# A change to a kernel

A Trainium2 kernel in Tile. Each change is traced through the code before it is run; then its result is given, and at the end why.

## The inputs

From the reference program:

~~~python
D_MODEL = 1024
BATCH = 1
SEQ = 2048
DEPTH = 1
DEC_BATCH = 1
DEC_SEQ = 2048
PAST_LEN = 128
HEAD_DIM = 64
N_HEADS = 8
N_KV_HEADS = 2
Q_PER_KV = N_HEADS // N_KV_HEADS
ATTN_WIDTH = N_HEADS * HEAD_DIM
KV_WIDTH = N_KV_HEADS * HEAD_DIM
N_FGROUPS = 8
FGROUP_DIM = 64
F_WIDTH = N_FGROUPS * FGROUP_DIM
MIX_WIDTH = ATTN_WIDTH + F_WIDTH
IN_WIDTH = ATTN_WIDTH + 2 * KV_WIDTH + ATTN_WIDTH + F_WIDTH + F_WIDTH
PLE_DIM = 256
GRID_W = 64
Q_BLOCK = 128
ROPE_THETA = 10000.0
EPS = 1e-6
kernel_name = "hybrid_gqa_fnet_encoder"
_drawn_inputs = setup_inputs
def setup_inputs(seed: int = 0) -> dict:
    key = jax.random.key(seed)
    ks = jax.random.split(key, 16)
    f32 = jnp.float32
    nrm = lambda k, shape, s: jax.random.normal(k, shape, f32) * s
    return {
        "x_prompt": nrm(ks[0], (BATCH, SEQ, D_MODEL), 1.0),
        "x_sample": nrm(ks[1], (DEC_BATCH, DEC_SEQ, D_MODEL), 1.0),
        "p_prompt": nrm(ks[2], (DEPTH, BATCH, SEQ, PLE_DIM), 1.0),
        "p_sample": nrm(ks[3], (DEPTH, DEC_BATCH, DEC_SEQ, PLE_DIM), 1.0),
        "g_norm": 1.0 + nrm(ks[4], (DEPTH, D_MODEL), 0.02),
        "w_in": nrm(ks[5], (DEPTH, D_MODEL, IN_WIDTH), D_MODEL ** -0.5),
        "g_q": 1.0 + nrm(ks[6], (DEPTH, HEAD_DIM), 0.02),
        "g_k": 1.0 + nrm(ks[7], (DEPTH, HEAD_DIM), 0.02),
        "w_fmix": nrm(ks[8], (DEPTH, N_FGROUPS, FGROUP_DIM, FGROUP_DIM), FGROUP_DIM ** -0.5),
        "w_out": nrm(ks[9], (DEPTH, MIX_WIDTH, D_MODEL), MIX_WIDTH ** -0.5),
        "g_ple": 1.0 + nrm(ks[10], (DEPTH, D_MODEL), 0.02),
        "w_ple_gate": nrm(ks[11], (DEPTH, D_MODEL, D_MODEL), D_MODEL ** -0.5),
        "w_ple": nrm(ks[12], (DEPTH, PLE_DIM, D_MODEL), PLE_DIM ** -0.5),
        "g_final": 1.0 + nrm(ks[13], (D_MODEL,), 0.02),
    }
def setup_inputs(seed=0):
    import zlib
    import numpy as np
    out = dict(_drawn_inputs(seed))
    spreads = {}
    factors = {'g_norm': 7.738,
     'g_q': 8.0,
     'g_k': 8.0,
     'g_ple': 64.0,
     'g_final': 7.503,
     'p_prompt': 2.987,
     'p_sample': 2.979,
     'w_ple_gate': 4.461,
     'w_ple': 2.982}
    for name, (base, spread) in spreads.items():
        noise = np.random.default_rng([zlib.crc32(name.encode()), seed]).standard_normal(out[name].shape)
        drawn = base * np.exp(spread * noise) if base else spread * noise
        out[name] = __import__('jax').numpy.asarray(drawn.astype(out[name].dtype))
    for name, factor in factors.items():
        out[name] = (out[name] * factor).astype(out[name].dtype)
    return out
~~~

## The kernel

This version passes the check below. Parts that the changes do not touch are left out, as marked.

~~~python
import math
from contextlib import ExitStack
import numpy as np
import concourse.bass as bass
import concourse.tile as tile
import concourse.bass_isa as bass_isa
from concourse import mybir
F32 = mybir.dt.float32
F16 = mybir.dt.float16
I32 = mybir.dt.int32
AF = mybir.ActivationFunctionType
ALU = mybir.AluOpType
AX = mybir.AxisListType
PSUM = bass.MemoryType.PSUM
SEQ = 2048
DM = 1024
NT = 16
HD = 64
EPS = 1e-6
U_SC = 2.0 ** 8
W_EXP = 14
QK_EXP = 9
# ... lines 23 to 29 stand in the diff
NW = 14
AH = 2
FP = 2
# ... lines 33 to 35 left out
P32 = 7
WHOLE = 2 * NT - 2
STOPS = (6, 9, 12, 15, 18)
MB = 2
PAD = 6
# ... lines 41 to 47 stand in the diff
    order[8, :64] = 16 * p + 8
    for t in (0, 8):
        order[t, 64:] = (SEQ - order[t, :64]) % SEQ
    order[0, 64] = SEQ // 2
    p = np.arange(128)
    for t in range(1, 8):
# ... lines 54 to 111 stand in the diff
        c_dft1=c1.astype(f),
# ... lines 113 to 118 stand in the diff
    def __init__(self, ctx, tc, a, y):
        self.ctx, self.tc, self.nc = ctx, tc, tc.nc
        self.a, self.y = a, y
# ... lines 122 to 124 left out
        self.st = ep(tc.tile_pool(name="st", bufs=2))
# ... lines 126 to 129 left out
        self.dq, self.d1, self.nflush, self.bg = None, [], 0, iter(())
        self.slow, self.passed, self.step = [], set(), 0
        self.ahead = iter(())
        self.nw2k = 10
        self.sc = {}
        d = lambda n, s, t: nc.dram_tensor(n, s, t, kind="Internal").ap()
# ... lines 136 to 146 stand in the diff
        if self.grouped:
            p, n = (self.psF, "ps_f") if self.psX is None else (self.psG, "ps_g")
        elif self.psX is not None and self.nx % 8 < 5:
            p, n = self.psX, "ps_x"
        else:
            p, n = (self.psF, "ps_f") if self.nx % (8 if self.psX is not None else 3) % 5 == 2 else (self.psG, "ps_g")
        return p.tile([128, 512], F32, name=n)
    def group_bank(self):
        p, n = (self.psX, "ps_x") if self.psX is not None else (self.psG, "ps_g")
        return p.tile([128, 512], F32, name=n)
    def defer(self, fn, first=False):
# ... lines 158 to 161 left out
        def go():
            fn()
            tk[0] = self.nflush
        (self.d1 if first else self.dq).append(go)
        return tk
    def defer_slow(self, fn):
# ... lines 168 to 171 left out
        def go():
            fn()
            tk[0] = self.nflush - 1
# ... lines 175 to 177 left out
        for _ in range(min(n, len(self.slow))):
# ... lines 179 to 189 left out
    def after(self, ticket, more=0):
        while self.dq is not None and (ticket[0] is None or self.nflush <= ticket[0] + more):
            yield None
    def keep(self, name, shape, dt=F32):
        return self.const.tile(shape, dt, name=name, tag=name)
    def rsqrt(self, x, n, u="", e=None, st=None):
        st = st or self.st
        e = e or self.nc.vector
        tl = lambda m: st.tile([128, n], F32, name=f"rs{u}{n}_{m}", tag=f"rs{u}{n}_{m}", bufs=2)
# ... lines 199 to 217 left out
    def pow2(self, name, m, exp):
        nc, st = self.nc, self.st
        mm = st.tile([128, 1], F32, name="p2_mm")
        nc.gpsimd.partition_all_reduce(mm[:], m, 128, bass_isa.ReduceOp.max)
        return self.pow2_all(name, mm, exp)
    def pow2_all(self, name, mm, exp):
# ... lines 224 to 230 left out
        nc.vector.tensor_scalar(out=s[:].bitcast(I32), in0=p[:].bitcast(I32), scalar1=-1,
                                scalar2=(254 + exp) << 23, op0=ALU.mult, op1=ALU.add)
        nc.vector.tensor_scalar(out=i[:], in0=p[:], scalar1=2.0 ** -exp, scalar2=None, op0=ALU.mult)
# ... lines 234 to 236 left out
        self.nc.vector.tensor_scalar(out=t[:], in0=ap, scalar1=f, scalar2=None, op0=ALU.mult)
        return t
    def mul1(self, name, a, b):
# ... lines 240 to 245 stand in the diff
        def load(i):
            if i < 8 * len(blocks):
# ... lines 248 to 253 stand in the diff
        for b, (name, src, cols, g, dest) in enumerate(blocks):
            mx = st.tile([128, 8], F32, name="w_mx")
            for k in range(8):
                nc.vector.tensor_reduce(out=mx[:, k:k + 1], in_=sl[8 * b + k], op=ALU.max, axis=AX.X,
                                        apply_absolute_value=True)
                yield 0.0
            if g is not None:
# ... lines 261 to 265 left out
            mm = st.tile([128, 1], F32, name="p2_mm")
# ... lines 267 to 284 left out
    def weight_far(self, name, src, cols, g, pool):
        nc, st = self.nc, self.st
        sl, ahead, nk = {}, AH, src.shape[0] // 128
        def load(j):
            if j < 2 * nk:
                sl[j] = pool.tile([128, 512], F32, name="w_st", tag="w2k", bufs=self.nw2k)
# ... lines 291 to 301 left out
        mm = st.tile([128, 1], F32, name="p2_mm")
        def scale():
# ... lines 304 to 319 left out
        for _ in range(2):
# ... lines 321 to 334 left out
    def embed_rows(self, pool):
        nc, st = self.nc, self.st
        src = [self.a[n].rearrange("a o (t r) d -> r (a o t) d", t=NT) for n in ("p_prompt", "p_sample")]
        self.ptd = nc.dram_tensor("ptd", (2 * NT, 128, 4, 128), F16, kind="Internal").ap()
        self.pb = self.keep("pb", [128, 2 * NT])
        tl = {}
        def load(i):
            if i < NT:
                tl[i] = pool.tile([128, 2, 256], F32, name="p_in", tag="w2k", bufs=self.nw2k)
# ... lines 344 to 374 left out
    def mm(self, ps, lhs, rhs, n=512, ks=8):
        i = 0
        for k in range(ks):
            for ia, ib in SPLIT3:
                self.nc.tensor.matmul(ps, lhs(ia, k), rhs(ib, k), start=(i == 0), stop=(i == 3 * ks - 1))
                i += 1
            if k + 1 < ks:
# ... lines 382 to 390 stand in the diff
        self.gp = self.keep("gp", [128, 8])
        nc.gpsimd.dma_start(self.gn[:], a["g_norm"].rearrange("o (k p) -> p (o k)", p=128))
# ... lines 393 to 396 left out
        self.gb = {}
        for n in ("g_q", "g_k"):
# ... lines 399 to 405 stand in the diff
        nc, a, st = self.nc, self.a, self.st
        self.gqk = []
        for n in ("g_q", "g_k"):
            gb = self.gb[n]
            m = st.tile([128, 1], F32, name="g_m")
            nc.vector.tensor_reduce(out=m[:], in_=gb[:], op=ALU.max, axis=AX.X, apply_absolute_value=True)
            s, i = self.pow2_all(n, m, QK_EXP)
            self.sc[n] = i
# ... lines 414 to 416 left out
            for d in range(4):
                src = d ^ 1
                nc.vector.tensor_scalar(out=t[:, 64 + 16 * d:80 + 16 * d], in0=gb[:, 16 * src:16 * src + 16],
                                        scalar1=(ns if d % 2 == 0 else s)[:], scalar2=None, op0=ALU.mult)
            self.gqk.append(t)
# ... lines 422 to 440 stand in the diff
        st = self.st
        for n in ("q", "kv"):
            self.inv(n)
        for n in ("q", "kv"):
            t = self.mul1("sq_" + n, self.sc["inv_" + n][:], self.sc["inv_" + n][:])
            self.sc["ms_" + n] = self.scaled("ms_" + n, t[:], 1.0 / HD)
        t = self.mul1("qk_i", self.sc["g_q"][:], self.sc["g_k"][:])
        self.sc["s_scale"] = self.scaled("s_scale", t[:], HD ** -0.5)
        self.sc["s_nscale"] = self.scaled("s_nscale", t[:], -(HD ** -0.5))
    def inv(self, n):
        self.sc["inv_" + n] = self.scaled("inv_" + n, self.sc[n][:], 1.0 / U_SC)
# ... lines 452 to 474 left out
    def project(self, P, PU, W, early, later, wkv, wq, wf, wgf, wga, bg, mid):
        nc, st = self.nc, self.st
        CH, NC = 2, NT // 2
        order = [0] * NC + [1] * NC
        steps = [(s, order[:i].count(s)) for i, s in enumerate(order)]
        n = len(steps)
        v3 = lambda ap: ap.rearrange("p (h d) -> p h d", d=64)
        X, SU, R, HL, U, Z, QN, T1, QS, VL, RT, PQ, PK, KD, KS = ({} for _ in range(15))
        stores, stores_next = [], []
        ok = lambda j: j is not None and 0 <= j < n
        heads = (("q", slice(0, 8), 8, 0), ("kv", slice(8, 10), 2, 1))
# ... lines 486 to 503 left out
        def square_z(i):
            sq = P.tile([128, CH, 10, 64], F32, name="sq", tag="sq", bufs=1)
            nc.scalar.activation(sq[:], Z[i][0][:], AF.Square)
            return sq
        def newton(iq, iu, sq):
            ms = P.tile([128, 11 * CH], F32, name="n_ms", bufs=2)
# ... lines 510 to 542 left out
                U[i] = P.tile([128, CH, 2, 8, 128], F16, name="uc", bufs=3)
# ... lines 544 to 550 left out
        def mm_q(i, tt):
            PQ[i, tt] = self.bank()
            uc = U[i]
            self.drain(self.mm(PQ[i, tt][:], lambda b, k: uc[:, tt, b, k, :], lambda b, k: W["q"][:, b, k, :]))
        def mm_kv(i, tt):
            PK[i, tt] = self.bank()
            uc = U[i]
            self.drain(self.mm(PK[i, tt][:, :256], lambda b, k: uc[:, tt, b, k, :], lambda b, k: W["kv"][:, b, k, :],
                               256))
        def mm_tile(i, tt):
            s, c = steps[i]
            t = c * CH + tt
            if tt == 0:
                Z[i] = (P.tile([128, CH, 10, 64], F32, name="z", bufs=2),
                        P.tile([128, CH, 2, 64], F32, name="vs", bufs=2))
# ... lines 566 to 591 left out
        def rope_q(i):
            qn, t1, rt = QN.pop(i), T1[i], RT.pop(i)
            t2 = P.tile([128, CH, 10, 64], F32, name="t2", bufs=1)
# ... lines 595 to 618 left out
        def lo_q(i):
# ... lines 620 to 638 left out
            stores_next.append(lambda: self.last_stores.dma_start(self.kTd[s][:, :, c].rearrange("v p y r -> p v y r"), kT[:]))
        def sweep_part(us):
            while us > 0 and sweeps:
                try:
                    us -= next(sweeps[0])
                    if done:
                        done.append(True)
                        if len(done) % NBF == 0:
                            next(bg, None)
                        if len(done) % NBF == 2:
                            next(self.ahead, None)
# ... lines 650 to 657 stand in the diff
            hi_u(i)
            for tt in range(CH):
                lo_u(i, tt)
            if iq is not None:
# ... lines 662 to 665 left out
        def iteration(i):
            nonlocal stores, stores_next
            if ok(i + 4):
# ... lines 669 to 677 left out
            sq = square_z(i - 1) if ok(i - 1) else None
            if ok(i - 1) and i > 2:
                VL.pop((i - 1, 1))()
            if ok(i - 3):
                lo_q(i - 3)
            if ok(i - 2):
                rope_q(i - 2)
            rs = None
            if ok(i - 1) or ok(i + 2):
                rs = newton(i - 1 if ok(i - 1) else None, i + 2 if ok(i + 2) else None, sq)
            if ok(i):
                mm_tile(i, 0)
# ... lines 690 to 695 stand in the diff
            if ok(i + 2):
                hi_u(i + 2)
                for tt in range(CH):
                    lo_u(i + 2, tt)
            if ok(i + 4):
                load_x(i + 4, 1)
            if ok(i - 2):
                hi_q(i - 2)
            if ok(i):
                mm_tile(i, 1)
                append(i)
# ... lines 707 to 713 stand in the diff
                self.drain(self.ahead)
                self.last_stores = nc.gpsimd
# ... lines 716 to 719 left out
        def some(g, k):
            for _ in range(k):
# ... lines 722 to 766 left out
        for tt in range(CH):
            VL.pop((1, tt))()
        some(wga, 9)
        append(0)
        sweep_part(10.4)
# ... lines 772 to 774 left out
            f()
        del stores_next[:]
# ... lines 777 to 811 stand in the diff
            yield from self.mm(ps[:], lambda b, k: uc[:, tt, b, k, :], lambda b, k: W["gf"][:, b, k, :])
# ... lines 813 to 819 stand in the diff
        w2k = lambda n, k=512: pool.tile([128, 512], F32, name=n, tag="w2k", bufs=self.nw2k)
        n = CH * 128
        for r in range(4):
            ps = self.bank()
            yield from self.mm(ps[:, :n], lambda b, k: W["ga"][:, b, k, r * 128:(r + 1) * 128],
                               lambda b, k: uc[:, :, b, k, :], n)
            gt = w2k("gat")
            def more(r=r, gt=gt):
                nc.vector.tensor_reduce(out=self.tmax[s][:, c * 4 + r:c * 4 + r + 1], in_=gt[:, :n], op=ALU.max,
                                        axis=AX.X, apply_absolute_value=True)
                nc.gpsimd.dma_start(self.agd[s][1, r * 128:(r + 1) * 128, c * n:(c + 1) * n], gt[:, :n])
            self.silu2(gt[:, :n], ps[:, :n], self.sc["h_ga"], w2k("th"), more)
    def silu2(self, out, z, half, th, then):
        nc = self.nc
        n = out.shape[-1]
        nc.scalar.activation(th[:, :n], z, AF.Tanh, scale=half[:])
        self.defer(lambda: nc.vector.scalar_tensor_tensor(out=out, in0=th[:, :n], scalar=1.0, in1=z,
                                                          op0=ALU.add, op1=ALU.mult), True)
        self.defer(then)
# ... lines 839 to 857 stand in the diff
        def tiles(dma, i, y, dram, sb, load):
# ... lines 859 to 884 stand in the diff
                    todo.pop(0)()
        def mix(t, fT, fx):
# ... lines 887 to 898 stand in the diff
                    yield 0.86
            def both():
                for y in range(2):
                    nc.vector.tensor_tensor(out=fo[y][:], in0=ps[:], in1=fo[1][:],
                                            op=ALU.subtract if y else ALU.add)
                    nc.gpsimd.tensor_tensor(out=fo[y][:], in0=fo[y][:], in1=GF.pop((t, y))[:], op=ALU.mult)
            def fin():
                for y in range(2):
                    c = 2 * (t % 8) + y
                    nc.vector.tensor_reduce(out=self.fmax[t // 8][:, c:c + 1], in_=fo[y][:], op=ALU.max,
                                            axis=AX.X, apply_absolute_value=True)
                    tiles(nc.sync.dma_start, t, y, self.fod, fo[y], False)
            self.defer(both, True)
# ... lines 912 to 955 stand in the diff
    def unit_order(self):
        units = []
        for s in range(2):
            a, b = [[(s, kv, t) for t in range(NT)] for kv in range(2)]
            head, tail = (a[:LAG], []) if s else ([], b[NT - LAG:])
            a, b = a[len(head):], b[:NT - len(tail)]
            mix = sorted([((i + 0.5) / len(a), 0, x) for i, x in enumerate(a)] +
                         [((i + 0.5) / len(b) + 1e-3, 1, x) for i, x in enumerate(b)])
            units += head + [x for _, _, x in mix] + tail
        return units
    def attention(self, kvp):
# ... lines 967 to 969 left out
        last = {units[u][:2]: u for u in range(n)}
        kt, vt, Q, P, O, MX, ACC, AT, M4, S, MR, AR = ({} for _ in range(12))
# ... lines 972 to 984 left out
        def load_q(u):
# ... lines 986 to 988 left out
            src = self.qTd[s][t][:, 4 * kv:4 * kv + 4, :]
# ... lines 990 to 993 left out
        def scores(u, j):
            s, kv, t = units[u]
            P[u, j] = p = pool.tile([128, 2, 512], F32, name="p32", bufs=P32)
            k = kt[s, kv, j // 4]
            todo = [] if j else [(kone, MR.pop(u))]
# ... lines 999 to 1001 left out
            for i, (w, q) in enumerate(todo):
                for e in range(2):
                    sl = slice(64 * e, 64 * e + 64)
# ... lines 1005 to 1022 left out
        def maxima(u, k, first=False):
            s, kv, t = units[u]
            h, half = k // 2, k % 2
# ... lines 1026 to 1030 left out
            for c in range(2):
                sl = slice(64 * c, 64 * c + 64)
# ... lines 1033 to 1070 left out
                AT[u] = at = pool.tile([128, 2, 128], F32, name="at", bufs=2)
# ... lines 1072 to 1090 left out
        self.kvp = kvp
# ... lines 1092 to 1119 left out
        for g in range(8 * n + 7):
# ... lines 1121 to 1131 left out
            self.drain(lead(g))
# ... lines 1133 to 1155 left out
        sc, inv = self.pow2_all(f"mix{s}", b, W_EXP)
# ... lines 1157 to 1163 left out
        ps = self.bank()
        nc.tensor.matmul(ps[0:64, 0:128], m[:], self.ident[:], start=True, stop=True)
        r, mm = [st.tile([128, 4], F32, name=f"mx4{b}", bufs=1) for b in "rs"]
# ... lines 1167 to 1170 left out
        ps = self.bank()
# ... lines 1172 to 1176 left out
    def outp(self, pool0, ow, open_pool):
# ... lines 1178 to 1180 left out
        X, M, PT, HT, IN, TK, TM = ({} for _ in range(7))
        ok = lambda t: 0 <= t < N2
# ... lines 1183 to 1223 left out
        def out3(t, n):
            hT = HT[t]
            def fin(ps):
# ... lines 1227 to 1230 left out
                def products():
                    pp = self.bank()
                    self.drain(self.mm(pp[:], lambda b, k: PT[t][:, 2 * b + k, :], lambda b, k: wp[n][:, b, k, :],
# ... lines 1234 to 1295 left out
                sq = pool.tile([128, DM], F16, name="sq", bufs=1)[:]
# ... lines 1297 to 1386 left out
        first = load(0)
# ... lines 1388 to 1398 left out
        todo, held, started, due, tm, tk, t4 = [], [], [], [], [], {}, {}
# ... lines 1400 to 1422 left out
    def drain(self, g):
        for _ in g:
            pass
    def interleave(self, att, fill, total, steps):
        budget, done, n, live = 0.0, 0.0, float(steps), True
# ... lines 1428 to 1447 left out
    def run(self):
        nc, tc, a = self.nc, self.tc, self.a
        w_in = a["w_in"][0]
# ... lines 1451 to 1453 left out
        with pool("psA", 5, space=PSUM) as self.psX, pool("A", side="right") as A:
            with pool("A1", side="right") as A1:
# ... lines 1456 to 1467 left out
                for n in ("q", "kv"):
                    W[n] = A.tile([128, 2, 8, cols[n][1] - cols[n][0]], F16, name="wr_" + n)
# ... lines 1470 to 1473 left out
                WP = w_stack.enter_context(pool("wts", 3))
# ... lines 1475 to 1488 left out
                def wtile(n):
                    def go():
                        self.WF[n] = WP.tile([128, 2, 8, 512], F16, name="w_" + n, tag="w16")
                        return self.WF[n]
# ... lines 1493 to 1495 left out
                wf = self.weights([block("f", wtile("f"))], stage, 8)
# ... lines 1497 to 1517 left out
        self.att = AP = att_stack.enter_context(pool("att"))
# ... lines 1519 to 1522 left out
        def att():
            yield self.atts.send(AP)
            yield from self.atts
        def fill():
# ... lines 1527 to 1532 stand in the diff
                        w = pool.tile([128, 2, 8, 512], F16, name="w_" + n, tag="w16")
                        ow[n] = [w[:, b] for b in range(2)]
# ... lines 1535 to 1538 left out
                self.WF.clear()
                calls = []
                def hook(n=1):
                    calls.append(n)
                    for _ in range(n if n > 1 else len(calls) % 2):
                        if wl:
                            wl.pop(0)()
                out, go = iter(()), None
                for us in self.fourier2(B, hook):
# ... lines 1548 to 1550 left out
                    go = go or next(out, None)
                    yield us
                hook(16)
            while not go:
                yield None
                go = next(out)
# ... lines 1557 to 1562 left out
        with pool("psD", 5, space=PSUM) as self.psX:
            self.drain(f)
        fill_stack.close()
        w_stack.close()
    def out_consts(self, pool):
        nc, a = self.nc, self.a
        wp = [pool.tile([128, 2, 2, 512], F16, name=f"wp{n}") for n in range(2)]
        gfin = pool.tile([128, DM], F32, name="gfin")
        return (wp, gfin), [lambda n=n: nc.sync.dma_start(wp[n][:], self.wd[f"wp{n}"]) for n in range(2)] + [
# ... lines 1572 to 1578 stand in the diff
def arrange(inputs):
    order = token_order().reshape(-1)
# ... lines 1581 to 1586 stand in the diff
    out = np.empty_like(y)
    out[:, token_order().reshape(-1)] = y
    return out
def kernel(**inputs):
# ... lines 1591 to 1594 left out
    src = arrange(inputs)
    for name, arr in src.items():
# ... lines 1597 to 1603 left out
~~~

## The check

Each version is built for the chip and then run in the instruction-level simulator with its race detector on. The run must end, and the outputs must be finite and agree with the reference within bounds. A version can fail by a data race, a semaphore race, a deadlock, NaN or inf, wrong values, a read of memory that it has not written, or a refusal by the build. The simulator fills memory that was never written with NaN and refuses most reads of bytes that still belong to an earlier tile. Tile gives a tile its slot at its first write; tiles of one tag take their slots in the order in which the code first writes them, while other ready work may be reordered; a deadlock over slots is found when the kernel is built.

## Change 1, to the kernel above

~~~diff
--- before.py
+++ after.py
@@ -23,7 +23,7 @@
 V_SC = 2.0 ** -18
 K_ONE = 2.0 ** 12
 CAP = 5.0
-FILL = 765.0
+FILL = 756.0
 AHEAD = 14
 PVG = 4
 NBF = 5
@@ -41,7 +41,11 @@
 _E = mybir.EngineType
 ALL = {_E.PE, _E.Activation, _E.DVE, _E.Pool, _E.SP}
 SPLIT3 = ((0, 0), (0, 1), (1, 0))
-def token_order():
+EVEN = 8 * 33
+CHB = ((0, 0, range(3)), (0, 99, range(3, 6)), (0, EVEN - 128, range(6, 8)),
+       (1, 0, range(4)), (1, 512 - EVEN - 128, range(4, 8)))
+BLOCKS = (1, 2, 3, 4, 5, 6, 7, 0) + tuple(range(8, 16))
+def base_order():
     p = np.arange(64)
     order = np.zeros((NT, 128), int)
     order[0, :64] = 16 * p
@@ -54,58 +58,80 @@
         order[t] = 16 * (p // 16 + 8 * (p % 16)) + t
         order[t + 8] = SEQ - order[t]
     return order
+def token_order():
+    return base_order().reshape(2, NT // 2, 128).transpose(1, 0, 2).reshape(NT, 128)
 def shape_constants():
     f = np.float32
-    order = token_order()
     inv = (f(10000.0) ** (-np.arange(16, dtype=f) / f(16))).astype(f)
     row = np.repeat(np.arange(32, dtype=f), 64)
     col = np.tile(np.arange(64, dtype=f), 32)
     ar, ac = row[:, None] * inv, col[:, None] * inv
     ang = np.concatenate([ar, ar, ac, ac], -1).astype(np.float64)
     rope = np.concatenate([np.cos(ang), np.sin(ang)], -1).astype(f)
-    rope = rope[order]
-    groups = [[0, 16, 32, 48], [8, 24, 40, 56]]
+    rope = rope[token_order()]
+    order = base_order()
+    groups = [[0, 16, 32, 48, 8, 24, 40, 56]]
     for t in range(1, 8):
-        groups += [[t + 16 * i for i in range(4)], [16 - t + 16 * i for i in range(4)]]
-    c1 = np.zeros((3, 128, 128))
-    for v, t in enumerate((0, 8, 1)):
-        r = (order[t] - t) // 16
-        for g, ms in enumerate(groups):
-            for i, m in enumerate(ms):
-                a = 2 * np.pi * ((r * m) % 128) / 128
-                c1[v, :, 8 * g + 2 * i] = np.cos(a)
-                c1[v, :, 8 * g + 2 * i + 1] = np.cos(np.pi * r) if m == 0 else -np.sin(a)
+        groups.append([t + 16 * i for i in range(4)] + [16 - t + 16 * i for i in range(4)])
+    c1 = np.zeros((6, 128, 128))
+    r = (order[1] - 1) // 16
+    r0, r8 = order[0] // 16, (order[8] - 8) // 16
+    for g, ms in enumerate(groups):
+        for i, m in enumerate(ms):
+            a = 2 * np.pi * ((r * m) % 128) / 128
+            c1[0, :, 16 * g + 2 * i] = np.cos(a)
+            c1[0, :, 16 * g + 2 * i + 1] = np.cos(np.pi * r) if m == 0 else -np.sin(a)
+            a = 2 * np.pi * ((r0 * m) % 128) / 128
+            c1[1, :, 8 * g + i], c1[2, :, 8 * g + i] = np.cos(a), np.sin(a)
+            a = 2 * np.pi * (((2 * r8 + 1) * m) % 256) / 256
+            c1[3, :, 8 * g + i] = np.cos(a)
+            c1[4, :, 8 * g + i] = np.cos(np.pi * r8) if m == 0 else np.sin(a)
+    c1[5, :, 0] = np.cos(np.pi * r0)
     def spectrum(g, tok):
-        re, im = np.zeros(128), np.zeros(128)
+        ev, od = np.zeros((16, 8)), np.zeros((16, 8))
         m = tok % 128
         conj = m > 64
         mm = 128 - m if conj else m
         i, slot = (0, 1) if mm == 64 else (groups[g].index(mm), 0)
-        for t in range(NT):
-            back = t > 8
-            w = np.exp(-2j * np.pi * (((24 - t if back else t) * tok) % SEQ) / SEQ)
-            if back:
-                w = w * np.exp(2j * np.pi * m / 128)
-            re[(2 * i + slot) * 16 + t], im[(2 * i + slot) * 16 + t] = w.real, w.imag
+        sg = -1.0 if conj else 1.0
+        for t in range(1, 8):
+            a = 2 * np.pi * ((t * tok) % SEQ) / SEQ
+            ev[2 * i + slot, t], od[2 * i + slot, t] = np.cos(a), np.sin(a)
             if mm not in (0, 64):
-                w = w * (-1j if conj != back else 1j)
-                re[(2 * i + 1) * 16 + t], im[(2 * i + 1) * 16 + t] = w.real, w.imag
-        return re, im
-    c2 = np.zeros((8, 128, 2, 2, 64))
+                ev[2 * i + 1, t], od[2 * i + 1, t] = sg * np.sin(a), -sg * np.cos(a)
+        alt = (-1.0) ** ((tok + sg * -mm) // 128)
+        if mm != 64:
+            ev[i, 0], ev[8 + i, 0] = 1.0, alt
+            if mm:
+                od[i, 0], od[8 + i, 0] = sg, sg * alt
+        else:
+            od[8, 0] = alt
+        return ev.reshape(-1), -od.reshape(-1)
+    c2 = np.zeros((8, 128, 2, 128))
+    c2x = np.zeros((2, 128, 128))
     for t in range(8):
-        for g in range(2):
-            for j in range(64):
-                tok = order[8 * g, j] if t == 0 else order[t, 64 * g + j]
-                c2[t, :, g, 0, j], c2[t, :, g, 1, j] = spectrum(2 * t + g, tok)
+        for j in range(128):
+            tok = order[t, j] if t else order[8 * (j // 64), j % 64]
+            c2[t, :, 0, j], c2[t, :, 1, j] = spectrum(t, tok)
+            if t == 0 and tok % 128 == 64:
+                c2x[1, 0, j] = 1.0
     a, b = spectrum(0, 0)[0], spectrum(0, SEQ // 2)[0]
-    c2[0, :, 0, 0, 0], c2[0, :, 0, 1, 0] = (a + b) / 2, 0
-    c2x = np.zeros((128, 128))
-    c2x[:, 0] = (a - b) / 2
+    c2[0, :, 0, 0], c2[0, :, 1, 0] = (a + b) / 2, 0
+    c2x[0, :, 0] = (a - b) / 2
+    sc = 1.0 / math.sqrt(2048 * 64)
+    m12, mask = np.zeros((64, 4, 128)), np.zeros((2, 128, 512))
     c = np.arange(64)
-    a = 2 * np.pi * (np.outer(c, c) % 64) / 64
-    sc = 1.0 / math.sqrt(2048 * 64)
-    m12 = np.stack([np.cos(a), np.sin(a)], 1) * sc
-    m12 = np.concatenate([m12, m12], -1)
+    for v, (y, first, heads) in enumerate(CHB[:1] + CHB[2:]):
+        for p in range(128):
+            h, k = divmod(first + p, 31 if y else 33)
+            if h < 8:
+                a = 2 * np.pi * ((c * (k + y)) % 64) / 64
+                m12[:, v, p] = (np.sin(a) if y else np.cos(a)) * sc
+    for y, first, heads in CHB:
+        for p in range(128):
+            h = (first + p) // (31 if y else 33)
+            if h in heads:
+                mask[y, p, 64 * h:64 * h + 64] = 1.0
     ident = np.eye(128)
     return dict(
         c_rope=np.ascontiguousarray(rope),
@@ -113,6 +139,7 @@
         c_dft2=c2.reshape(8, 128, 256).astype(f),
         c_dft2x=c2x.astype(f),
         c_m12=np.ascontiguousarray(m12.astype(f)),
+        c_mask=mask.astype(f),
         c_ident=ident.astype(f),
     )
 class Build:
@@ -136,11 +163,12 @@
         self.qTd = [d(f"qTd{s}", (NT, 128, 8, 128), F16) for s in range(2)]
         self.kTd = [d(f"kTd{s}", (2, 128, NT // 2, 3, 128), F16) for s in range(2)]
         self.vd = [d(f"vd{s}", (2, 128, NT, 64), F32) for s in range(2)]
-        self.gd = [d(f"gd{s}", (128, NT, 512), F32) for s in range(2)]
+        self.gd = [d(f"gd{s}", (128, NT // 2, 512), F32) for s in range(2)]
+        self.gxd = [d(f"gxd{s}", (64, EVEN), F32) for s in range(2)]
         self.gfd = [d(f"gfd{s}", (NT, 128, 512), F32) for s in range(2)]
         self.fod = [d(f"fod{s}", (NT, 128, 512), F32) for s in range(2)]
         self.agd = [d(f"agd{s}", (2, 512, SEQ), F32) for s in range(2)]
-        self.bdd = d("bdd", (128, 2, 4, 128), F32)
+        self.bdd = d("bdd", (128, 2, 512), F32)
         self.wd = {}
     def bank(self):
         self.nx += 1
@@ -240,6 +268,13 @@
         t = self.keep(name, [128, 1])
         self.nc.vector.tensor_tensor(out=t[:], in0=a, in1=b, op=ALU.mult)
         return t
+    def fold_cols(self, w):
+        g = self.nc.gpsimd
+        e = w[:, :EVEN].rearrange("p (h c) -> p h c", c=33)[:, :, 1:32]
+        o = w[:, EVEN:].rearrange("p (h c) -> p h c", c=31)
+        g.tensor_tensor(out=e, in0=e, in1=o, op=ALU.add)
+        g.tensor_scalar(out=o, in0=o, scalar1=-2.0, scalar2=None, op0=ALU.mult)
+        g.tensor_tensor(out=o, in0=o, in1=e, op=ALU.add)
     def weights(self, blocks, stage, ahead):
         nc, st = self.nc, self.st
         sl = {}
@@ -248,6 +283,8 @@
                 _, src, cols, _, _ = blocks[i // 8]
                 sl[i] = stage(i % 8, cols)
                 nc.sync.dma_start(sl[i], src[i % 8 * 128:(i % 8 + 1) * 128, :])
+                if blocks[i // 8][0] == "f":
+                    self.fold_cols(sl[i])
         for i in range(ahead):
             load(i)
             yield "loaded" if i == 7 else 0.0
@@ -382,9 +419,8 @@
                 yield 3 * n / 2400
         yield 3 * n / 2400
     def load_dft1x(self, pool, dma):
-        self.dft1x = pool.tile([128, 2, 128], F32, name="dft1x", bufs=1)
-        for i in range(2):
-            dma(self.dft1x[:, i], self.a["c_dft1"][i])
+        self.dft1x = pool.tile([128, 5, 64], F32, name="dft1x", bufs=1)
+        dma(self.dft1x[:], self.a["c_dft1"][1:6, :, :64].rearrange("v p c -> p v c"))
     def setup(self, tmp):
         nc, a = self.nc, self.a
         self.gn = self.keep("gn", [128, 8])
@@ -399,7 +435,7 @@
             self.gb[n] = tmp.tile([128, 64], F32, name="b_" + n)
             nc.gpsimd.dma_start(self.gb[n][:], a[n].to_broadcast([128, 64]))
         self.dft1 = tmp.tile([128, 128], F32, name="dft1", bufs=1)
-        nc.gpsimd.dma_start(self.dft1[:], a["c_dft1"][2])
+        nc.gpsimd.dma_start(self.dft1[:], a["c_dft1"][0])
         self.ident = self.keep("ident", [128, 128])
         nc.gpsimd.dma_start(self.ident[:], a["c_ident"])
     def setup2(self, tmp):
@@ -422,19 +458,21 @@
     def channel_map(self, pool):
         nc, a = self.nc, self.a
         tl = lambda n, *s: pool.tile(list(s), F32, name=n, tag="w2k", bufs=self.nw2k)
-        m12, wf, bd = tl("m12", 64, 2, 128), tl("wfm", 64, 8, 64), [tl("bd", 128, 4, 128) for _ in range(2)]
+        m12, wf = tl("m12", 64, 4, 128), tl("wfm", 64, 8, 64)
+        bd = [tl("bd", 128, 512) for _ in range(2)]
         nc.sync.dma_start(m12[:], a["c_m12"])
         nc.sync.dma_start(wf[:], a["w_fmix"].rearrange("o g c d -> c (o g) d"))
         for v in range(2):
-            nc.gpsimd.memset(bd[v][:], 0.0)
+            nc.sync.dma_start(bd[v][:], a["c_mask"][v])
         for _ in range(4):
             yield
         for v in range(2):
             ps = self.bank()
-            nc.tensor.matmul(ps[:], m12[:, v, :], wf[:].rearrange("c g d -> c (g d)"), start=True, stop=True)
-            pv = ps[:].rearrange("p (r e d) -> p r e d", e=2, d=64)
-            nc.vector.tensor_copy(bd[v][0:64, :, 0:64], pv[0:64, :, 0, :])
-            nc.vector.tensor_copy(bd[v][64:128, :, 64:128], pv[64:128, :, 1, :])
+            cut = 256 if v else 384
+            for i, sl in enumerate((slice(0, cut), slice(cut, 512))):
+                nc.tensor.matmul(ps[:, sl], m12[:, 2 * v + i, :], wf[:].rearrange("c g d -> c (g d)")[:, sl],
+                                 start=True, stop=True)
+            nc.vector.tensor_tensor(out=bd[v][:], in0=ps[:], in1=bd[v][:], op=ALU.mult)
             yield
             nc.sync.dma_start(self.bdd[:, v], bd[v][:])
     def scales(self):
@@ -650,8 +688,26 @@
                 except StopIteration:
                     del sweeps[0]
         sweeps, done = [], []
+        UF, FT, FS = {}, {}, {}
+        def fold_u(i, h):
+            FT[h] = P.tile([128, CH, 512], F32, name="f_t", tag="t2", bufs=1)
+            x = lambda b: U[i][:, :, b, 4 * h:4 * h + 4, :].rearrange("p t k r -> p t (k r)")
+            nc.gpsimd.tensor_tensor(out=FT[h][:], in0=x(0), in1=x(1), op=ALU.add)
+        def fold_s(i, h):
+            x = FT.pop(h)
+            FS[h] = P.tile([128, 2, 512], F32, name="f_s", tag="sq", bufs=1)
+            for y, op in enumerate((ALU.add, ALU.subtract)):
+                nc.gpsimd.tensor_tensor(out=FS[h][:, y], in0=x[:, 0], in1=x[:, 1], op=op)
+        def fold_hl(i, h):
+            if h == 0:
+                UF[i] = P.tile([128, 2, 2, 8, 128], F16, name="uf", bufs=1)
+            o = lambda b: UF[i][:, :, b, 4 * h:4 * h + 4, :].rearrange("p y k r -> p y (k r)")
+            x = FS.pop(h)
+            nc.scalar.activation(o(0), x[:], AF.Copy)
+            nc.vector.tensor_tensor(out=o(1), in0=x[:], in1=o(0), op=ALU.subtract)
+        folds = lambda i: ok(i) and steps[i][1] > 0
         def append(i):
-            sweeps.append(self.sweep_chunk(*steps[i], U.pop(i), P, self.WF))
+            sweeps.append(self.sweep_chunk(*steps[i], U.pop(i), UF, i, P, self.WF))
         def make_u(i, iq=None):
             sq = square_z(iq) if iq is not None else None
             rs = newton(iq, i, sq)
@@ -690,6 +746,16 @@
             if ok(i):
                 sweep_part(4.0)
                 VL.pop((i, 0))()
+            if folds(i):
+                sweep_part(1.5)
+                fold_u(i, 0)
+                fold_s(i, 0)
+                fold_u(i, 1)
+                sweep_part(8.0)
+                fold_hl(i, 0)
+                fold_s(i, 1)
+                sweep_part(8.0)
+                fold_hl(i, 1)
             sweep_part(1000.0 if i < n else (6.0, 9.0, 5.0, 100.0)[i - n])
             if ok(i - 1):
                 norm_q(i - 1, rs)
@@ -707,7 +773,6 @@
             if i == n - 3:
                 early()
             if i == n:
-                self.drain(bg)
                 later()
             if i == n + 3:
                 self.drain(bg)
@@ -777,35 +842,73 @@
         sq_u(3)
         sweep_part(11.6)
         mid()
+        fold_u(1, 0)
         make_u(3, 0)
         load_x(5, 1)
         sq_u(4)
+        fold_s(1, 0)
+        fold_u(1, 1)
+        sweep_part(3.0)
+        fold_hl(1, 0)
+        fold_s(1, 1)
+        sweep_part(6.0)
+        fold_hl(1, 1)
         sweep_part(1000.0)
         append(1)
         done.append(True)
         for i in range(2, n + 4):
             iteration(i)
-    def sweep_chunk(self, s, c, uc, pool, W):
-        yield from self.sweep_f(s, c, uc, pool, W)
+    def sweep_chunk(self, s, c, uc, UF, i, pool, W):
+        yield from self.sweep_f(s, c, uc, UF, i, pool, W)
         yield from self.sweep_ga(s, c, uc, pool, W)
-    def sweep_f(self, s, c, uc, pool, W):
+    def sweep_f(self, s, c, uc, UF, i, pool, W):
         nc = self.nc
         CH = 2
         w2k = lambda n, k=512: pool.tile([128, 512], F32, name=n, tag="w2k", bufs=self.nw2k)
-        F = {}
-        def first(tt):
-            t = c * CH + tt
+        F = []
+        half = (slice(0, EVEN), slice(EVEN, 512))
+        def out(ps):
+            F.append(w2k("ft"))
+            nc.scalar.activation(F[-1][:], ps[:], AF.Copy, scale=self.sc["inv_f"][:])
+        def first():
             pf = self.bank()
-            nc.tensor.matmul(pf[:], self.dft1[:] if t % 8 else self.dft1x[:, t // 8], F.pop(tt)[:], start=True, stop=True)
+            if c:
+                nc.tensor.matmul(pf[:], self.dft1[:], F[0][:], start=True, stop=True)
+            else:
+                for y, sl in enumerate(half):
+                    for t in range(CH):
+                        nc.tensor.matmul(pf[64 * t:64 * t + 64, sl], self.dft1x[:, 2 * t + y], F[t][:, sl],
+                                         start=True, stop=True)
             ge = w2k("ge")
             nc.scalar.activation(ge[:], pf[:], AF.Copy)
-            nc.gpsimd.dma_start(self.gd[s][:, t, :], ge[:])
-            return 0.86
-        for tt in range(CH):
+            if c:
+                nc.gpsimd.dma_start(self.gd[s][:, c, :], ge[:])
+                return 0.86
+            for t in range(CH):
+                nc.gpsimd.dma_start(self.gd[s].rearrange("(g y i) t d -> y g i t d", g=8, y=2)[t, :, :, 0, :],
+                                    ge[64 * t:64 * t + 64])
+            px, gx = self.bank(), w2k("ge")
+            nc.tensor.matmul(px[0:64, :EVEN], self.dft1x[:, 4], F[0][:, :EVEN], start=True, stop=True)
+            nc.scalar.activation(gx[0:64, :EVEN], px[0:64, :EVEN], AF.Copy)
+            nc.gpsimd.dma_start(self.gxd[s], gx[0:64, :EVEN])
+            return 1.3
+        if c:
             ps = self.bank()
-            yield from self.mm(ps[:], lambda b, k: uc[:, tt, b, k, :], lambda b, k: W["f"][:, b, k, :])
-            F[tt] = w2k("ft")
-            nc.scalar.activation(F[tt][:], ps[:], AF.Copy, scale=self.sc["inv_f"][:])
+            uf = UF.pop(i)
+            n = 0
+            for k in range(8):
+                for ia, ib in SPLIT3:
+                    for y, sl in enumerate(half):
+                        nc.tensor.matmul(ps[:, sl], uf[:, y, ia, k, :], W["f"][:, ib, k, sl], start=n == y == 0,
+                                         stop=n == 23, skip_group_check=True)
+                    n += 1
+                yield 0.64
+            out(ps)
+        else:
+            for tt in range(CH):
+                ps = self.bank()
+                yield from self.mm(ps[:], lambda b, k: uc[:, tt, b, k, :], lambda b, k: W["f"][:, b, k, :])
+                out(ps)
         for tt in range(CH):
             t = c * CH + tt
             ps = self.bank()
@@ -813,7 +916,8 @@
             gt = w2k("gt")
             self.silu2(gt[:], ps[:], self.sc["h_gf"], w2k("th"),
                        lambda t=t, gt=gt: nc.gpsimd.dma_start(self.gfd[s][t], gt[:]))
-            yield first(tt)
+            if tt == 0:
+                yield first()
     def sweep_ga(self, s, c, uc, pool, W):
         nc = self.nc
         CH = 2
@@ -839,19 +943,11 @@
     def fourier_first(self, pool):
         nc = self.nc
         self.F0 = C, G = {}, {}
-        self.cx = pool.tile([128, 128], F32, name="c2x", bufs=1)
-        for t in range(FP):
+        for t in BLOCKS[:FP]:
             C[t] = pool.tile([128, 2, 128], F32, name=f"c2_{t}", bufs=1)
             nc.sync.dma_start(C[t][:].rearrange("p g c -> p (g c)"), self.a["c_dft2"][t])
-            for g in range(2):
-                G[t, g] = (self.kvp.tile([128, 512], F32, name=f"g_in{t}{g}", tag="v1", bufs=2) if t else
-                           pool.tile([128, 512], F32, name=f"g_in{t}{g}", bufs=1))
-                r = 16 * t + 8 * g
-                nc.sync.dma_start(G[t, g][:], self.gd[0][r:r + 8].rearrange("r t d -> (r t) d"))
-            if t == 0:
-                nc.sync.dma_start(self.cx[:], self.a["c_dft2x"])
-        self.bd = pool.tile([128, 2, 4, 128], F32, name="bd", bufs=1)
-        nc.sync.dma_start(self.bd[:], self.bdd)
+            G[t] = self.kvp.tile([128, 512], F32, name=f"g_in{t}", tag="v1", bufs=2)
+            nc.sync.dma_start(G[t][:], self.gd[0][16 * t:16 * t + 16].rearrange("r t d -> (r t) d"))
     def fourier2(self, pool, hook):
         nc = self.nc
         w2k = lambda n: pool.tile([128, 512], F32, name=n, tag="w2k", bufs=self.nw2k)
@@ -859,26 +955,31 @@
             s, t = divmod(i, 8)
             go = lambda d, b: dma(b, d) if load else dma(d, b)
             if t:
-                go(dram[s][t + 8 * y], sb[:])
+                go(dram[s][2 * t + y], sb[:])
             else:
                 for g in range(2):
-                    go(dram[s][8 * g, 64 * y:64 * y + 64], sb[64 * g:64 * g + 64])
-        (C, G), GF, todo = self.F0, {}, []
+                    go(dram[s][g, 64 * y:64 * y + 64], sb[64 * g:64 * g + 64])
+        (C, G), X, GF, todo = self.F0, {}, {}, []
         def load_c(t):
             C[t] = pool.tile([128, 2, 128], F32, name="c2", bufs=FP + 1)
             nc.sync.dma_start(C[t][:].rearrange("p g c -> p (g c)"), self.a["c_dft2"][t % 8])
-        def load_g(t, g):
-            G[t, g] = w2k("g_in")
-            r = 16 * (t % 8) + 8 * g
-            nc.sync.dma_start(G[t, g][:], self.gd[t // 8][r:r + 8].rearrange("r t d -> (r t) d"))
+        def load_g(t):
+            G[t] = w2k("g_in")
+            r = 16 * (t % 8)
+            nc.sync.dma_start(G[t][:], self.gd[t // 8][r:r + 16].rearrange("r t d -> (r t) d"))
+            if t % 8 == 0:
+                X[t] = w2k("g_in")
+                nc.sync.dma_start(X[t][0:64, :EVEN], self.gxd[t // 8])
         def load_gf(t, y):
             GF[t, y] = w2k("gf_in")
             tiles(nc.sync.dma_start, t, y, self.gfd, GF[t, y], True)
         def loads(t):
-            if FP <= t < 16:
-                todo.extend([lambda: load_c(t), lambda: load_g(t, 0), lambda: load_g(t, 1)])
-            if 0 <= t - 1 < 16:
-                todo.extend([lambda: load_gf(t - 1, 0), lambda: load_gf(t - 1, 1)])
+            n, t = t, (BLOCKS + (None,))[min(t, 16)]
+            if FP <= n < 16:
+                todo.extend([lambda: load_c(t), lambda: load_g(t)])
+            if 0 <= n - 1 < 16:
+                p = BLOCKS[n - 1]
+                todo.extend([lambda: load_gf(p, 0), lambda: load_gf(p, 1)])
         def step():
             for _ in range(-(-len(todo) // 4) if len(todo) > 4 else 1):
                 if todo:
@@ -887,12 +988,18 @@
             fo = [w2k("fo") for _ in range(2)]
             for y in (1, 0):
                 ps = self.bank()
-                for r in range(4):
-                    o = ps[:, r * 128:(r + 1) * 128]
-                    x = fx if y else None
-                    nc.tensor.matmul(o, fT[:, r, y, :], self.bd[:, y, r, :], start=True, stop=x is None)
-                    if x is not None:
-                        nc.tensor.matmul(o, x[:, r, :], self.bd[:, 0, r, :], start=False, stop=True)
+                x = fx if y else None
+                for b, (v, _, h) in enumerate(CHB):
+                    if v == y:
+                        sl = slice(64 * h[0], 64 * h[-1] + 64)
+                        nc.tensor.matmul(ps[:, sl], fT[:, b, :], self.bd[:, y, sl], start=h[0] == 0 or x is None,
+                                         stop=x is None,
+                                         skip_group_check=True)
+                for b in range(3 if x is not None else 0):
+                    h = CHB[b][2]
+                    sl = slice(64 * h[0], 64 * h[-1] + 64)
+                    nc.tensor.matmul(ps[:, sl], x[:, b, :], self.bd[:, 0, sl], start=False, stop=b == 2,
+                                     skip_group_check=True)
                 if y:
                     nc.scalar.activation(fo[1][:], ps[:], AF.Copy)
                     step()
@@ -912,44 +1019,53 @@
             self.tick = self.defer(lambda: self.defer(lambda: self.defer(lambda: self.defer(fin))))
             step()
             yield 0.86
+        nc.sync.dma_start(self.bd[:], self.bdd)
+        self.cx = pool.tile([128, 2, 128], F32, name="c2x", bufs=1)
+        nc.sync.dma_start(self.cx[:], self.a["c_dft2x"].rearrange("v p c -> p v c"))
         for t in range(FP):
             loads(t)
             while todo:
                 todo.pop(0)()
         prev = iter(())
-        for t in range(16):
-            if t == 10:
+        for n, t in enumerate(BLOCKS):
+            if n == 10:
                 yield from self.after(half, 3)
                 yield "half"
-            loads(t + FP)
-            g, c = [G.pop((t, i)) for i in range(2)], C.pop(t)
-            fT = (pool.tile([128, 4, 2, 128], F32, name="fT", bufs=2) if t >= FP else
-                  self.att.tile([128, 4, 2, 128], F32, name="fT", tag="p32", bufs=P32))
+            loads(n + FP)
+            g, c, gx = G.pop(t), C.pop(t), X.pop(t, None)
+            fT = (pool.tile([128, 5, 128], F32, name="fT", bufs=2) if n >= FP else
+                  self.att.tile([128, 8, 128], F32, name="fT", tag="p32", bufs=P32))
             fx = None
             for i in range(2):
                 ps = self.bank()
-                for r in range(4):
-                    nc.tensor.matmul(ps[:, r * 128:(r + 1) * 128], g[i][:, r * 128:(r + 1) * 128], c[:, i, :],
-                                     start=True, stop=True)
-                nc.scalar.activation(fT[:, :, :, 64 * i:64 * i + 64], ps[:].rearrange("p (r y d) -> p r y d", r=4, y=2),
+                bs = [b for b in range(5) if CHB[b][0] == i]
+                for j, b in enumerate(bs):
+                    o, e = ps[:, j * 128:(j + 1) * 128], EVEN * i + CHB[b][1]
+                    last = gx is None or i > 0
+                    nc.tensor.matmul(o, g[:, e:e + 128], c[:, i, :], start=True, stop=last)
+                    if not last:
+                        nc.tensor.matmul(o, gx[0:64, e:e + 128], self.cx[0:64, 1], start=False, stop=True)
+                nc.scalar.activation(fT[:, bs[0]:bs[-1] + 1, :],
+                                     ps[:, :128 * len(bs)].rearrange("p (r d) -> p r d", d=128),
                                      AF.Copy, scale=self.sc["h_gf"][:])
                 hook()
                 step()
-                yield 0.86
+                yield 0.215 * len(bs)
                 u = next(prev, None)
                 if u is not None:
                     yield u
             if t % 8 == 0:
                 if t:
                     half = self.tick
-                fx = pool.tile([128, 4, 128], F32, name="fx", bufs=1)
+                fx = pool.tile([128, 3, 128], F32, name="fx", bufs=1)
                 ps = self.bank()
-                for r in range(4):
-                    nc.tensor.matmul(ps[:, r * 128:(r + 1) * 128], g[0][:, r * 128:(r + 1) * 128], self.cx[:],
+                for j in range(3):
+                    e = CHB[j][1]
+                    nc.tensor.matmul(ps[:, j * 128:(j + 1) * 128], g[:, e:e + 128], self.cx[:, 0],
                                      start=True, stop=True)
-                nc.scalar.activation(fx[:], ps[:].rearrange("p (r d) -> p r d", r=4), AF.Copy,
+                nc.scalar.activation(fx[:], ps[:, :384].rearrange("p (r d) -> p r d", d=128), AF.Copy,
                                      scale=self.sc["h_gf"][:])
-                yield 0.86
+                yield 0.64
             prev = mix(t, fT, fx)
         yield from prev
         yield from self.after(self.tick, 3)
@@ -1527,6 +1643,7 @@
             self.nw2k = NW
             self.small = C0 = fill_stack.enter_context(pool("C0", side="right"))
             with pool("B", side="right") as B:
+                self.bd = B.tile([128, 2, 512], F32, name="bd")
                 ow = {}
                 def wload(n, k, pool):
                     if k == 0:
@@ -1572,7 +1689,7 @@
             lambda: nc.sync.dma_start(gfin[:], a["g_final"].rearrange("(o d) -> o d", o=1).to_broadcast([128, DM]))]
 _INS = ["x_prompt", "x_sample", "p_prompt", "p_sample", "g_norm", "w_in", "g_q", "g_k", "w_fmix", "w_out",
         "g_ple", "w_ple_gate", "w_ple", "g_final"]
-_CONSTS = ["c_rope", "c_dft1", "c_dft2", "c_dft2x", "c_m12", "c_ident"]
+_CONSTS = ["c_rope", "c_dft1", "c_dft2", "c_dft2x", "c_m12", "c_mask", "c_ident"]
 def build(tc, args, outs):
     with ExitStack() as ctx:
         Build(ctx, tc, args, outs).run()
@@ -1581,6 +1698,9 @@
     src = {n: np.ascontiguousarray(inputs[n]) for n in _INS}
     for n in ("x_prompt", "x_sample", "p_prompt", "p_sample"):
         src[n] = np.ascontiguousarray(src[n][..., order, :])
+    w = src["w_in"][..., 1280:1792].reshape(*src["w_in"].shape[:-1], 8, 64)
+    parts = [w[..., :33].reshape(*w.shape[:-2], EVEN), w[..., :32:-1].reshape(*w.shape[:-2], 512 - EVEN)]
+    src["w_in"] = np.concatenate([src["w_in"][..., :1280], *parts, src["w_in"][..., 1792:]], -1)
     src.update(shape_constants())
     return src
 def restore(y):
~~~

### Trace

1. Hunks in order.
 - `FILL` 765 to 756: a budget.
 - `EVEN` = 264, `CHB`, `BLOCKS`; `token_order` now interleaves base tiles t and t+8.
 - Constants: `c_dft1` (6,128,128), `c_dft2`, `c_dft2x` (2,128,128), `c_m12` (64,4,128), new `c_mask`.
 - DRAM: `gd` (128,8,512), new `gxd` (64,264), `bdd` (128,2,512).
 - `fold_cols`: GpSimd in place on the staged "f" weight.
 - `dft1x` [128,5,64]; `channel_map` by mask.
 - `fold_u/fold_s/fold_hl`: tags t2, sq, new `uf` (bufs=1).
 - `project`: folds placed, one `self.drain(bg)` removed.
 - `sweep_f`: one folded product for c>0, a special path for c=0.
 - `fourier_first`, `fourier2`: new block order, `fT` [128,5,128], `fx` [128,3,128], `X` from `gxd`, `self.bd` in pool B.
 - `arrange`: columns 1280:1792 of `w_in` reordered.

2. Token order. The reshape (2,8,128) transposed gives new tile 2t+y = base t+8y, so chunk c holds base tiles c and c+8. For t=1..7 the base sets `order[t + 8] = SEQ - order[t]`, hence the two tiles of a chunk mirror each other row by row. Rope uses `rope[token_order()]`, `arrange` and `restore` use the same function, and `tiles` uses `2 * t + y`. For t=0 base tile 0's two halves go to `[g=0, 64y..]` and base 8's to `[g=1, ...]`, now indices 0 and 1. Consistent.

3. Weight fold. Per head the even part is channels 0..32 and `w[..., :32:-1]` is 63 down to 33. `e` takes columns 1..31 and `o` 31 columns, so channel 1 pairs with 63 and 31 with 33. `e+=o`; `o*=-2`; `o+=e` gives a−b. Loading precedes the fold in code and the absolute-max reduction follows it, so the power-of-two scale sees folded values. Each op writes its own input in place at identical addresses.

4. Accumulation in `sweep_f`, c>0. `start=n == y == 0` means n==y and y==0, true only for the first of 48 matmuls. That one clears the bits of the whole bank and writes columns 0:264; n=0,y=1 writes 264:512 with clear bits and therefore overwrites. From n=1 both halves add. The Trainium skill's PSUM page describes this idiom (`first_mm` only on the first matmul issued there, disjoint columns). Eight k times three pairs gives n=23 last, matching `stop`.

5. c=0. `pf[64 * t:64 * t + 64, sl]` with `dft1x[:, 2 * t + y]` has 64 output columns of the stationary operand at partitions 0 or 64. Four `start=True` matmuls each write fresh places; clearing bits leaves data, and nothing adds. `pf` is fully written before the copy. `dft1x` indices 0..3 are c_dft1[1..4], 4 is c_dft1[5]; the 64 columns are 8 groups of 8 values, as `groups` has. The DMA destination `[t, :, :, 0, :]` is [8,8,512] against a [64,512] source: equal element count and order, rows 16g+8t+i. Whether the builder demands equal ranks is not printed; it stays a residual doubt. `spectrum` uses `ev[i,0]`, `ev[8+i,0]`, agreeing with row-major (r t) of 16 rows by 8. Every row of `gd` at t=0 is written (16·8=128).

6. m=64 at base 0. c1[5] column 0 only, so `gx` has 64 written rows, 63 of them zero. `c2x[1,0,j]` selects tokens with remainder 64. In `fourier2` `g` starts, `gx[0:64]` adds immediately, before the next j's `start=True`; no open group is cleared. Highest column 136+128=264: inside what was loaded. For base 8, the sine at m=64 sits in the m=0 slot as cos(πr8), and `od[8, 0] = alt` reads it. The cosine there is zero.

7. Channel map. Even blocks start at 0, 99, 136: heads 0–2 occupy 0..98, 3–5 99..197, 6–7 198..263. 99 = 3·33, so block 1 may share variant 0 of `m12`; `cut`=384 separates heads 6–7. Odd starts 0 and 120: heads 0–3 end at 123, 4–7 run 124..247; `cut`=256. The mask zeroes foreign rows. VectorE takes one PSUM input and one SBUF input: legal.

8. `mix`. y=1 with `fx`: block 3 starts, block 4 has start False on cleared bits and overwrites, then three `x` matmuls add. Without `fx` every block starts and nothing adds. All 512 columns are covered for each y. Column 0: (a+b)/2 plus or minus (a−b)/2 gives tokens 0 and 1024.

9. Does `uf` with one slot deadlock? Chunk i−1's reads take 8·0.64 = 5.12; `fold_hl(i, 0)` comes after `sweep_part` of 4.0, 1.5 and 8.0, so all reads of the older tile stand earlier in the code. Chunk 0 uses none; chunk 8 has c=0 and no fold. In the prologue `fold_hl(1, 0)` is the first writer.

10. Tags t2 and sq. Order: fold_u 0 (t2), fold_s 0 (reads t2, writes sq), fold_u 1 (t2 again), fold_hl 0 reads sq, fold_s 1 (sq again), fold_hl 1. Each reader precedes the next writer. `square_z`'s tile is handed to `newton` before the folds. In the prologue `make_u(3, 0)` takes sq between fold_u and fold_s, also closed. The tiles are 4 KiB in slots of 5 KiB. Whether `rope_q`'s t2 lives past `rope_q` (lines 595 to 618) is left out.

11. Removed `drain(bg)` at i==n. What `later` does is partly unseen. `fourier_first` formerly read `bdd`, written by `channel_map`; that read has moved to the start of `fourier2`, after the remaining `drain(bg)` and `drain(self.ahead)` at n+3. No printed line shows an earlier need.

12. `BLOCKS` puts t=0 and t=8 next to each other while `fx` has bufs=1. In trip n=8, i=0, `next(prev, None)` emits mix(0)'s y=1 matmuls, the only readers of the old `fx`; the new `fx` is written after both i trips. Closed. `half = self.tick` at t=8 is set after the second `next(prev)`, hence mix(0)'s ticket, the last of sequence 0. The loader maps n=16 and beyond to None, guarded by `n < 16`. First `G` tiles: two on tag v1, bufs=2. Early `fT` has 8·128 floats, the p32 size, and only 5 blocks are read, all written.

13. Space: `uf` adds 8 KiB in P, and `bd` moves to B; the totals cannot be formed.

14. No printed line fails. The riskiest new access is the shared-bank accumulation of `sweep_f`, closed by `start=n == y == 0`. The remaining doubts are the DMA rank, the space for `uf` and the unseen life of t2. A pass is forecast.

Verdict before the run: it passes the check (chance of passing: 77 in 100).

### Result

The version passed the check. It also gave the right result on a Trainium2 chip.

## Why change 1 passed

A near version deadlocked:

~~~text
DeadlockException: Deadlock detected!
Tile sq_971 (needed by I-972, InstActivation from kernel.py::544) is waiting for a slot of tag 'sq' (without tag= or offset=, a tile's tag is its name) of pool 'A1' (bufs=1); all of that tag's slots are held by f_s_968.
If the tiles on a line above must be live at the same time, raise bufs= for their tag or give some of them another tag.
  line 1718, in kernel: with tile.TileContext(nc) as tc:
~~~

From that version to this one:

~~~diff
--- before.py
+++ after.py
@@ -844,11 +844,12 @@
         mid()
         fold_u(1, 0)
-        fold_s(1, 0)
         make_u(3, 0)
         load_x(5, 1)
+        sq_u(4)
+        fold_s(1, 0)
+        fold_u(1, 1)
+        sweep_part(3.0)
         fold_hl(1, 0)
-        fold_u(1, 1)
         fold_s(1, 1)
-        sq_u(4)
         sweep_part(6.0)
         fold_hl(1, 1)
@@ -899,6 +900,6 @@
                 for ia, ib in SPLIT3:
                     for y, sl in enumerate(half):
-                        nc.tensor.matmul(ps[:, sl], uf[:, y, ia, k, :], W["f"][:, ib, k, sl], start=n == 0,
-                                         stop=n == 23)
+                        nc.tensor.matmul(ps[:, sl], uf[:, y, ia, k, :], W["f"][:, ib, k, sl], start=n == y == 0,
+                                         stop=n == 23, skip_group_check=True)
                     n += 1
                 yield 0.64
@@ -992,10 +993,11 @@
                     if v == y:
                         sl = slice(64 * h[0], 64 * h[-1] + 64)
-                        nc.tensor.matmul(ps[:, sl], fT[:, b, :], self.bd[:, y, sl], start=True, stop=x is None,
+                        nc.tensor.matmul(ps[:, sl], fT[:, b, :], self.bd[:, y, sl], start=h[0] == 0 or x is None,
+                                         stop=x is None,
                                          skip_group_check=True)
                 for b in range(3 if x is not None else 0):
                     h = CHB[b][2]
                     sl = slice(64 * h[0], 64 * h[-1] + 64)
-                    nc.tensor.matmul(ps[:, sl], x[:, b, :], self.bd[:, 0, sl], start=False, stop=True,
+                    nc.tensor.matmul(ps[:, sl], x[:, b, :], self.bd[:, 0, sl], start=False, stop=b == 2,
                                      skip_group_check=True)
                 if y:
~~~

The easiest place to break is the prologue's single slot of tag `sq`. It serves `square_z` (`tag="sq", bufs=1`), `fold_s` (`name="f_s", tag="sq", bufs=1`) and `sq_u` (`name="jk", tag="sq", bufs=1`). Tiles of one tag are first written in code order, so the reader that frees one tile must not be held behind the next tile's writer, by data or by a fixed engine order.

The near version ran `fold_s(1, 0)` before `make_u(3, 0)`, and `fold_hl(1, 0)`, the only reader of that `f_s`, after it. `make_u` opens with `square_z(iq)`, so its Square activation asked for the slot first. The message names exactly this: sq_971, needed by I-972, waits while f_s_968 holds the slot. It does not print the rest of the cycle; likely the release waits on `fold_hl`, placed behind the blocked `make_u`. No program came out, so that version's values and chip behaviour are not run.

The passing version puts `make_u(3, 0)` ahead of `fold_s(1, 0)`. Its `sq` is handed to `newton(iq, i, sq)` first; then each `f_s` is written and read by its own `fold_hl` before the next one is written. In `iteration`, `square_z(i - 1)` and `newton` likewise precede the folds.

The deciding rule comes from the code and the message: with one slot, a tile's last reader must come before the next tile's first writer wherever it would otherwise be held behind that writer, by data or by a fixed engine order.

The trace in hindsight. Step 10 decided it: "`make_u(3, 0)` takes sq between fold_u and fold_s, also closed" is exactly the order that the near version lacked. Recounted: 48 matmuls in the folded product, 8 KiB for `uf`, 5.12 against a budget of 13.5 before `fold_hl(i, 0)`, and 4 KiB tiles in 5 KiB slots all hold. Step 10 left `rope_q`'s t2 to unprinted lines, step 11 left `later` to them, and step 13 could form no space total. The build settles the DMA rank, the space and the slot order; the separate chip run, not the simulator, supports correctness on the chip.

To carry over. When new tiles borrow an existing tag with `bufs=1`, list every first write and last read of that tag in code order, the tiles allocated inside called helpers such as `make_u` included. A borrowed tile whose reader stands after another user's first write can deadlock the build.
